# A change to a kernel

A Trainium2 kernel in raw Bass for eight cores. Each change is traced through the code before it is run; then its result is given, and at the end why.

## The inputs

From the reference program:

~~~python
D_MODEL = 2048
BATCH = 4
SEQ = 4096
DEPTH = 1
POOL_WIDTH = D_MODEL // 2
POOL_WINDOWS = (2, 4, 8, 16)
N_POOL_GROUPS = len(POOL_WINDOWS)
POOL_GROUP = POOL_WIDTH // N_POOL_GROUPS
CONV_WIDTH = D_MODEL // 2
CONV_KERNEL = 31
D_FF = ((8 * D_MODEL // 3 + 255) // 256) * 256
N_BRANCHES = 2
IN_WIDTH = POOL_WIDTH + 2 * CONV_WIDTH + N_BRANCHES * D_MODEL
FFN_RESIDUAL_WEIGHT = 0.5
EPS = 1e-6
kernel_name = "gated_pool_conformer_macaron_block"
def setup_inputs(seed: int = 0) -> dict:
    key = jax.random.key(seed)
    ks = jax.random.split(key, 24)
    f32 = jnp.float32
    def nrm(k, shape, fan_in, scale=1.0):
        return (jax.random.normal(k, shape, f32) * (scale * fan_in ** -0.5)).astype(f32)
    def gain(k, shape):
        return (1.0 + 0.02 * jax.random.normal(k, shape, f32)).astype(f32)
    L = DEPTH
    return {
        "x": jax.random.normal(ks[0], (BATCH, SEQ, D_MODEL), f32),
        "ffn1_norm": gain(ks[1], (L, D_MODEL)),
        "ffn1_w_in": nrm(ks[2], (L, D_MODEL, 2 * D_FF), D_MODEL),
        "ffn1_w_out": nrm(ks[3], (L, D_FF, D_MODEL), D_FF),
        "mix_norm": gain(ks[4], (L, D_MODEL)),
        "w_in": nrm(ks[5], (L, D_MODEL, IN_WIDTH), D_MODEL),
        "b_in": (0.02 * jax.random.normal(ks[6], (L, IN_WIDTH), f32)).astype(f32),
        "pool_w_grp": nrm(ks[7], (L, N_POOL_GROUPS, POOL_GROUP, POOL_GROUP), POOL_GROUP),
        "pool_scale": gain(ks[8], (L, POOL_WIDTH)),
        "pool_w_proj": nrm(ks[9], (L, POOL_WIDTH, D_MODEL), POOL_WIDTH),
        "conv_dw": nrm(ks[10], (L, CONV_KERNEL, CONV_WIDTH), CONV_KERNEL),
        "conv_b": (0.02 * jax.random.normal(ks[11], (L, CONV_WIDTH), f32)).astype(f32),
        "conv_ln_g": gain(ks[12], (L, CONV_WIDTH)),
        "conv_ln_b": (0.02 * jax.random.normal(ks[13], (L, CONV_WIDTH), f32)).astype(f32),
        "conv_w_proj": nrm(ks[14], (L, CONV_WIDTH, D_MODEL), CONV_WIDTH),
        "w_out": nrm(ks[15], (L, D_MODEL, D_MODEL), D_MODEL),
        "ffn2_norm": gain(ks[16], (L, D_MODEL)),
        "ffn2_w_in": nrm(ks[17], (L, D_MODEL, 2 * D_FF), D_MODEL),
        "ffn2_w_out": nrm(ks[18], (L, D_FF, D_MODEL), D_FF),
        "final_norm": gain(ks[19], (D_MODEL,)),
    }
~~~

## The kernel

This version passes the check below. Parts that the changes do not touch are left out, as marked.

~~~python
from contextlib import ExitStack
import numpy as np
import concourse.bass as bass
import concourse.mybir as mybir
from concourse.bass_utils import run_bass_kernel_spmd
F32 = mybir.dt.float32
BF16 = mybir.dt.bfloat16
AF = mybir.ActivationFunctionType
ALU = mybir.AluOpType
D = 2048
DFF = 5632
NKD = D // 128
NKF = DFF // 128
SEQ = 4096
BATCH = 4
TOK_CORE = 2048
T = 1024
HALO = 32
WCOL = T + HALO
NT = TOK_CORE // T
POOLW = 1024
CONVW = 1024
KCONV = 31
INW = POOLW + 2 * CONVW + 2 * D
EPS = 1e-6
RING = 4
NBANK = 8
PE, ACT, DVE, POOL, SP = "tensor", "scalar", "vector", "gpsimd", "sync"
ENGS = (PE, ACT, DVE, POOL, SP)
# ... lines 30 to 32 left out
C_NF = C_N3 + NKD
C_BIN = C_NF + NKD
C_PSC = C_BIN + INW // 128
C_CVB = C_PSC + 8
C_LNG = C_CVB + 8
C_LNB = C_LNG + 8
C_CVK = C_LNB + 8
C_MASK = C_CVK + 8 * KCONV
C_EPS = C_MASK + 1
C_INVC = C_EPS + 1
NCST = C_INVC + 4 * HALO
class Buf:
    __slots__ = ("name", "w", "r")
    def __init__(self, name):
        self.name = name
        self.w = None
        self.r = []
class Prog:
    def __init__(self, nc, stack, dry=False):
        self.nc = nc
        self.stack = stack
        self.dry = dry
        self.q = {e: [] for e in ENGS}
        self.sems = {}
        self.cnt = {}
        self.seen = {e: {} for e in ENGS}
        for e in ENGS:
            self.newsem(e)
        self.n_ops = 0
    def newsem(self, key):
        if not self.dry:
            self.sems[key] = self.stack.enter_context(self.nc.semaphore("s_" + str(key)))
        self.cnt[key] = 0
        return key
    def _deps(self, eng, reads, writes):
        need = {}
        def add(tok, raw):
            if tok is None:
                return
            key, val, teng = tok
            if teng == eng and key == eng and eng == PE:
                return
            if need.get(key, 0) < val:
                need[key] = val
# ... lines 77 to 83 left out
        for key, val in need.items():
# ... lines 85 to 87 left out
        return out
    def op(self, eng, fn, reads=(), writes=(), semkey=None, incval=1):
        if self.dry:
            return None
        waits = self._deps(eng, reads, writes)
        key = semkey if semkey is not None else eng
        self.cnt[key] += incval
        tok = (key, self.cnt[key], eng)
        sems = self.sems
        sem = sems[key]
        def emit(e, waits=waits, fn=fn, sem=sem, incval=incval):
            for k, v in waits:
                e.wait_ge(sems[k], v)
            fn(e).then_inc(sem, incval)
        self.q[eng].append(emit)
        self.n_ops += 1
        for b in writes:
            b.w = tok
            b.r = []
        for b in reads:
            b.r.append(tok)
        return tok
    def wait_for(self, eng, bufs):
        if self.dry:
            return
        waits = self._deps(eng, bufs, ())
        sems = self.sems
        def emit(e, waits=waits):
            for k, v in waits:
                e.wait_ge(sems[k], v)
        self.q[eng].append(emit)
    def emit_all(self):
        with self.nc.Block() as block:
            for ename in ENGS:
                lst = self.q[ename]
                if not lst:
                    continue
                def body(e, lst=lst):
                    for f in lst:
                        f(e)
                getattr(block, ename)(body)
THIRDS = [(0, 352), (352, 704), (704, 1056)]
HALVES = [(32, 544), (544, 1056)]
PG = 528
NPG = NKF
class WStream:
    def __init__(self, P, ring):
        self.P = P
        self.ring = ring
        self.n = 0
        self.bufs = [Buf(f"ring{i}") for i in range(RING)]
        self.semk = [P.newsem(f"ring{i}") for i in range(RING)]
        self.early = []
    def get(self, wt, k0, nk, c0, gate=()):
        if self.early:
            return self.early.pop(0)
        s = self.n % RING
        self.n += 1
        src = wt[k0 * 128:(k0 + nk) * 128, c0:c0 + 256].rearrange("(kc p) c -> p kc c", p=128)
        dst = self.ring[s]
        self.P.op(POOL, lambda e, dst=dst, src=src, nk=nk: e.dma_start(out=dst[:, 0:nk, :], in_=src),
                  reads=list(gate), writes=[self.bufs[s]], semkey=self.semk[s], incval=16)
        return s
def emit_program(nc, st, dr):
    P = Prog(nc, st)
    def sb(name, shape, dt):
        return st.enter_context(nc.sbuf_tensor(name, shape, dt))
    H = sb("H", [128, NKD, WCOL], BF16)
    BIG = sb("BIG", [128, NPG * PG], F32)
    SG = sb("SG", [128, 8 * PG], F32)
    CST = sb("CST", [128, NCST], F32)
    ONES = sb("ONES", [128, 128], F32)
    NTMP = 4
    TMP = [sb(f"TMP{i}", [128, WCOL], F32) for i in range(NTMP)]
    RS = sb("RS", [128, WCOL], F32)
    ACC = sb("ACC", [128, WCOL], F32)
    ACC2 = sb("ACC2", [128, WCOL], F32)
    GH = sb("GH", [128, 8, HALO], F32)
    UH = sb("UH", [128, 8, 16], F32)
    ring = [sb(f"ring{i}", [128, 16, 256], BF16) for i in range(RING)]
    banks = [st.enter_context(nc.psum_tensor(f"bank{i}", [128, 512], F32)) for i in range(NBANK)]
    W = WStream(P, ring)
    ACTB = BIG[:].bitcast(BF16).rearrange("p (c w) -> p c w", w=WCOL)
    GC = BIG[:, 0:20 * PG].rearrange("p (c w) -> p c w", w=WCOL)
    SGBF = SG[:].bitcast(BF16).rearrange("p (c w) -> p c w", w=WCOL)
    XS = SG[:].rearrange("p (c w) -> p c w", w=WCOL)
    XHV = H[:].rearrange("p c w -> p (c w)").bitcast(F32).rearrange("p (c w) -> p c w", w=WCOL)
    BIGX = BIG[:].rearrange("p (c w) -> p c w", w=WCOL)
# ... lines 176 to 179 left out
    b_CST, b_ONES = Buf("CST"), Buf("ONES")
    SEGB = [0, 352, 368, 512, 544, 704, 880, 1024, 1056]
    b_RSs = [Buf(f"RS{q}") for q in range(len(SEGB) - 1)]
    b_ACCs = [Buf(f"ACCs{q}") for q in range(len(SEGB) - 1)]
    b_ACC2, b_GH, b_UH = Buf("ACC2"), Buf("GH"), Buf("UH")
    b_ACC = b_ACCs
    b_bank = [Buf(f"bank{i}") for i in range(NBANK)]
    def seg(bufs, lo, hi):
        return [b for q, b in enumerate(bufs) if SEGB[q] < hi and SEGB[q + 1] > lo]
    def rsb(lo, hi):
        return seg(b_RSs, lo, hi)
    def gcb(s):
        return [pg[2 * s], pg[2 * s + 1]]
    def xsb(s):
        return [sgp[2 * s], sgp[2 * s + 1]]
    def merged(j):
        return ACTB[:, 20 + j, :]
    def pld(j):
        return ACTB[:, 36 + j, :]
    def sgb(j):
        return SGBF[:, j, :] if j < 8 else ACTB[:, 28 + j, :]
    def sgb_b(j):
        return [sgp[j]] if j < 8 else [pg[28 + j]]
    def uslot(s):
        return BIG[:, (20 + 4 * s) * PG:(24 + 4 * s) * PG].rearrange("p (c w) -> p c w", w=WCOL)
    def uslot_b(s):
        return pg[20 + 4 * s:24 + 4 * s]
    def ptile(s):
        return BIG[:, (28 + 4 * s) * PG:(32 + 4 * s) * PG].rearrange("p (c w) -> p c w", w=WCOL)
    def ptile_b(s):
        return pg[28 + 4 * s:32 + 4 * s]
    CNPG = [12, 13, 14, 15, 16, 17, 18, 19]
    CSLOT = [8, 9, 0, 1, 2, 3, 4, 5]
    state = {"bank": 0, "tmp": 0, "pe": 0.0, "tm": (0.0, 0.0)}
    held = set()
    def nbank():
        i = state["bank"]
        while i in held:
            i = (i + 1) % NBANK
        state["bank"] = (i + 1) % NBANK
        return i
    def ntmp():
        i = state["tmp"]
        state["tmp"] = (i + 1) % NTMP
        return i
    def cst(c):
        return CST[:, c:c + 1]
    def tl(pieces, i):
        if len(pieces) == 3:
            return pieces[i]
        return (i * 528, i * 528 + 512)
    def tlb(t, pieces, i):
        if len(pieces) == 3:
            return b_T[t][2 * i:2 * i + 2]
        return b_T[t][3 * i:3 * i + 3]
    P.op(SP, lambda e: e.dma_start(out=CST[:], in_=dr["cst"]), writes=[b_CST], semkey=P.newsem("cload"), incval=16)
    P.op(DVE, lambda e: e.memset(ONES[:], 1.0), writes=[b_ONES])
    xT, outT = dr["xT"], dr["outT"]
    dx = {k: [Buf(f"{k}_{j}") for j in range(NKD)] for k in ("x2", "x3", "x4")}
    b_out = [Buf(f"out{j}") for j in range(NKD)]
    sem_slot = {}
    def slot_sem(kind, s):
        if (kind, s) not in sem_slot:
            sem_slot[(kind, s)] = P.newsem(f"{kind}{s}")
        return sem_slot[(kind, s)]
    def load(dst, dst_b, src, src_b, key):
        P.op(SP, lambda e: e.dma_start(out=dst, in_=src), reads=src_b, writes=dst_b, semkey=key, incval=16)
    def rows(t, j):
        return t[j * 128:(j + 1) * 128, :]
    def mm_group(dsts, s, kb, nk, nkc, m, rhs, pieces):
        def mm(e):
            ins = None
            for kc in range(nk):
                k = kb + kc
                for (lo, hi), d in zip(pieces, dsts):
                    ins = e.matmul(banks[d][:, 0:hi - lo], ring[s][:, kc, m * 128:(m + 1) * 128], rhs(k)[:, lo:hi],
                                   start=(k == 0), stop=(k == nkc - 1))
            return ins
        return mm
    def proj(wt, nkc, c0, rhs, rb, pieces, stream=False, order=None, mid=None):
        dst = [[nbank() for _ in pieces] for m in range(2)]
        step = sum(max(hi - lo, 60) / 2400.0 + 0.0022 for lo, hi in pieces)
        for kb in range(0, nkc, 16):
            nk = min(16, nkc - kb)
            s = W.get(wt, kb, nk, c0)
            if stream:
                ks = order if order is not None else list(range(nk))
                for q, kc in enumerate(ks):
                    def mm(e, s=s, kc=kc, q=q):
                        ins = None
                        for m in range(2):
                            for (lo, hi), d in zip(pieces, dst[m]):
                                ins = e.matmul(banks[d][:, 0:hi - lo], ring[s][:, kc, m * 128:(m + 1) * 128],
                                               rhs(kc)[:, lo:hi], start=(q == 0), stop=(q == nkc - 1))
                        return ins
                    P.op(PE, mm, reads=[W.bufs[s]] + rb(kc), writes=[b_bank[d] for m in range(2) for d in dst[m]])
                    if mid is not None and q in mid:
                        mid[q](dst)
                state["pe"] += 2 * nk * step
                state["tm"] = (state["pe"], state["pe"])
            else:
                deps = [b for k in range(kb, kb + nk) for b in rb(k)]
                tm = []
                for m in range(2):
                    P.op(PE, mm_group(dst[m], s, kb, nk, nkc, m, rhs, pieces), reads=[W.bufs[s]] + deps,
                         writes=[b_bank[d] for d in dst[m]])
                    state["pe"] += nk * step
                    tm.append(state["pe"])
                state["tm"] = tuple(tm)
        return dst
    def rhs_H(k):
        return H[:, k, :]
    def hb(k):
        return [b_H[k]]
    class Finish:
        def __init__(self, acc, b_acc, n, dst, b_dst, lo0):
            self.acc, self.b_acc, self.n, self.dst, self.b_dst, self.lo0 = acc, b_acc, n, dst, b_dst, lo0
            self.at = []
        def mm(self, lo, hi, bnk, off):
            P.op(PE, lambda e: e.matmul(banks[bnk][:, off:off + hi - lo], ONES[:], self.acc[:, lo:hi],
                                        start=True, stop=True),
                 reads=self.b_acc + [b_ONES], writes=[b_bank[bnk]])
            self.at.append((lo, hi, bnk, off))
        def main(self):
            if self.lo0 == 0:
                pcs = [(0, 512), (512, 1024)]
            else:
                pcs = HALVES
            for lo, hi in pcs:
                self.mm(lo, hi, nbank(), 0)
        def rest(self, bnk):
            if self.lo0 == 0:
                self.mm(1024, 1056, bnk, 352)
        def root(self, p0, p1):
            cuts = [0, 352, 512, 704, 1024, 1056] if self.lo0 == 0 else [32, 288, 544, 800, 1056]
            for lo, hi in zip(cuts, cuts[1:]) if p0 == self.lo0 else ():
                a, z, bnk, off = next(q for q in self.at if q[0] <= lo and hi <= q[1])
                b_d = seg(self.b_dst, lo, hi)
                P.op(ACT, lambda e, lo=lo, hi=hi, bnk=bnk, o=off + lo - a: e.activation(
                    out=self.dst[:, lo:hi], in_=banks[bnk][:, o:o + hi - lo], func=AF.Sqrt, bias=cst(C_EPS),
                    scale=1.0 / self.n), reads=[b_bank[bnk], b_CST], writes=b_d + ([b_bank[bnk]] if off else []))
            for lo, hi in zip(cuts, cuts[1:]):
                if lo < p0 or hi > p1:
                    continue
                b_d = seg(self.b_dst, lo, hi)
                P.op(DVE, lambda e, lo=lo, hi=hi: e.reciprocal(out=self.dst[:, lo:hi], in_=self.dst[:, lo:hi]),
                     reads=b_d, writes=b_d)
    def stats_rs(acc, b_acc, lo):
        f = Finish(acc, b_acc, D, RS, b_RSs, lo)
        return {11: lambda dst: f.main(), 15: lambda dst: f.rest(dst[0][0])}, f.root
    class Stats:
        def __init__(self, acc, b_acc, lo, cg):
            self.acc, self.b_acc, self.lo, self.cg = acc, b_acc, lo, cg
            self.k = 0
            self.first = None
            self.pend = []
        def flush(self):
# ... lines 337 to 350 left out
            self.pend = []
        def feed(self, j, x, xb, h_dve=False):
            lo = self.lo
            n = WCOL - lo
            t = ntmp()
            P.op(ACT, lambda e: e.activation(out=TMP[t][:, 0:n], in_=x[:, lo:WCOL], func=AF.Square),
                 reads=xb, writes=b_T[t])
            if self.cg is not None:
                cg = self.cg + j
                if h_dve:
                    P.op(DVE, lambda e: e.tensor_scalar(out=H[:, j, lo:WCOL], in0=x[:, lo:WCOL], scalar1=cst(cg),
                                                        scalar2=None, op0=ALU.mult),
                         reads=xb + [b_CST], writes=[b_H[j]])
                else:
                    P.op(ACT, lambda e: e.activation(out=H[:, j, lo:WCOL], in_=x[:, lo:WCOL], func=AF.Copy,
                                                     scale=cst(cg)), reads=xb + [b_CST], writes=[b_H[j]])
            self.pend.append(t)
    def ffn_in(w_in, pieces, stats0, hooks):
        for b in range(NKF // 2):
            dg = proj(w_in, NKD, b * 256, rhs_H, hb, pieces, stream=(b == 0), mid=stats0[0] if b == 0 else None)
            ts = [ntmp(), ntmp()]
            if b == 0:
                work = [(m, i) for i in range(len(pieces)) for m in range(2)]
            else:
                work = [(m, i) for m in range(2) for i in range(len(pieces))]
            for m, i in work:
                lo, hi = pieces[i]
                if b == 0 and m == 0:
                    stats0[1](lo, hi)
                a, z = tl(pieces, i)
                t = ts[m]
                tb = tlb(t, pieces, i)
                P.op(DVE, lambda e, t=t, a=a, z=z, lo=lo, hi=hi, d=dg[m][i]: e.tensor_tensor(
                    out=TMP[t][:, a:z], in0=banks[d][:, 0:hi - lo], in1=RS[:, lo:hi], op=ALU.mult),
                    reads=[b_bank[dg[m][i]]] + rsb(lo, hi), writes=tb)
                P.op(ACT, lambda e, t=t, a=a, z=z: e.activation(out=TMP[t][:, a:z], in_=TMP[t][:, a:z], func=AF.Silu),
                     reads=tb, writes=tb)
            du = proj(w_in, NKD, DFF + b * 256, rhs_H, hb, pieces)
            for m in range(2):
                for i in range(len(pieces)):
                    lo, hi = pieces[i]
                    a, z = tl(pieces, i)
                    t = ts[m]
                    tb = tlb(t, pieces, i)
                    P.op(DVE, lambda e, t=t, a=a, z=z, lo=lo, hi=hi, d=du[m][i]: e.tensor_tensor(
                        out=TMP[t][:, a:z], in0=banks[d][:, 0:hi - lo], in1=TMP[t][:, a:z], op=ALU.mult),
                        reads=[b_bank[du[m][i]]] + tb, writes=tb)
                for i in range(len(pieces)):
                    lo, hi = pieces[i]
                    a, z = tl(pieces, i)
                    t = ts[m]
                    tb = tlb(t, pieces, i)
                    j = 2 * b + m
                    P.op(DVE, lambda e, t=t, a=a, z=z, lo=lo, hi=hi, j=j: e.tensor_tensor(
                        out=ACTB[:, j, lo:hi], in0=TMP[t][:, a:z], in1=RS[:, lo:hi], op=ALU.mult),
                        reads=tb + rsb(lo, hi), writes=[pg[j]])
            if b in hooks:
                hooks[b]()
    def out_stage(wt, nkc, rhs, rb, pieces, scale, home, x_load, x_store, stats, side=None, ahead=4, stream=False):
        lo = pieces[0][0]
        for cb in range(NKD // 2):
            dy = proj(wt, nkc, cb * 256, rhs, rb, pieces, stream=stream and cb == 0)
            stats.flush()
            for m in range(2):
                j = 2 * cb + m
                x, xb, _ = home(j)
                for i, (a, z) in enumerate(pieces):
                    P.op(DVE, lambda e, x=x, a=a, z=z, d=dy[m][i]: e.scalar_tensor_tensor(
                        out=x[:, a:z], in0=banks[d][:, 0:z - a], scalar=scale, in1=x[:, a:z],
                        op0=ALU.mult, op1=ALU.add), reads=[b_bank[dy[m][i]]] + xb, writes=xb)
                stats.feed(j, x, xb)
            for m in range(2):
                x_store(2 * cb + m)
            for m in range(2):
                if 2 * cb + m + ahead < NKD:
                    x_load(2 * cb + m + ahead)
            if side is not None:
                side(cb)
        stats.flush()
    def store_to(name, home, lo=HALO):
        def f(j):
            x, xb, key = home(j)
            P.op(SP, lambda e: e.dma_start(out=rows(dr[name], j)[:, lo:WCOL], in_=x[:, lo:WCOL]), reads=xb,
                 writes=[dx[name][j]], semkey=slot_sem("st_", key), incval=16)
        return f
    def load_from(name, home, lo=HALO):
        def f(j):
            x, xb, key = home(j)
            load(x[:, lo:WCOL], xb, rows(dr[name], j)[:, lo:WCOL], [dx[name][j]], slot_sem("ld_", key))
        return f
    def load_input(ti, home, late=()):
        def f(j):
            x, xb, key = home(j)
            if ti == 0:
                load(x[:, 0:WCOL], xb, xT[j * 128:(j + 1) * 128, 0:WCOL], list(late), slot_sem("ld_", key))
            else:
                c0 = HALO + ti * T
                load(x[:, HALO:WCOL], xb, xT[j * 128:(j + 1) * 128, c0:c0 + T], [], slot_sem("ld_", key))
        return f
    def home4(j):
        s = j % 4
        return XS[:, s, :], xsb(s), f"xs{s}"
    def home2(base):
        def f(j):
            s = base + j % 2
            return XS[:, s, :], xsb(s), f"xs{s}"
        return f
    def home_last(j):
        if 4 <= j < 12:
            c = j - 4
            return XHV[:, c, :], [b_H[2 * c], b_H[2 * c + 1]], f"xh{c}"
        if j < 4:
            x, xb = [(RS[:], b_RSs), (ACC2[:], [b_ACC2]), (TMP[2][:], b_T[2]), (TMP[3][:], b_T[3])][j]
            return x, xb, f"xl{j}"
        s = j % 4
        return XS[:, s, :], xsb(s), f"xs{s}"
    def home_big(j):
        return BIGX[:, j, :], [pg[2 * j], pg[2 * j + 1]], f"xb{j}"
    def home_x2(j):
        if j >= 12:
            return home4(j)
        return BIGX[:, 10 + j, :], [pg[20 + 2 * j], pg[21 + 2 * j]], f"xb{10 + j}"
    def mixer(ti, pieces, stats0):
        first = ti == 0
        lo0 = pieces[0][0]
        cv = {"n": 0, "ready": 0, "t": 0.0}
        state["pe"] = 0.0
        def conv_op():
            q = cv["n"]
            cv["n"] += 1
            pr, r = divmod(q, 2 * KCONV)
            i, jj = divmod(r, 2)
            j = 2 * pr + jj
            g, c = GC[:, j, :], GC[:, CSLOT[j], :]
            gb, cb_ = gcb(j), gcb(CSLOT[j])
            if i == 0:
                P.op(DVE, lambda e: e.tensor_scalar(
                    out=c[:, HALO:WCOL], in0=g[:, 2:2 + T], scalar1=cst(C_CVK + j * KCONV), scalar2=cst(C_CVB + j),
                    op0=ALU.mult, op1=ALU.add), reads=gb + [b_CST], writes=cb_)
            else:
                P.op(DVE, lambda e: e.scalar_tensor_tensor(
                    out=c[:, HALO:WCOL], in0=g[:, 2 + i:2 + i + T], scalar=cst(C_CVK + j * KCONV + i),
                    in1=c[:, HALO:WCOL], op0=ALU.mult, op1=ALU.add), reads=gb + cb_ + [b_CST], writes=cb_)
        def until(t):
            while cv["n"] < 2 * KCONV * cv["ready"] and cv["t"] + 1.3 <= t + 0.6:
                conv_op()
                cv["t"] += 1.3
            cv["t"] = max(cv["t"], t)
        def dve(cost, t):
            until(t)
            cv["t"] += cost
        def sig(b_out, out, d, n, cbias):
            P.op(ACT, lambda e: e.activation(out=out, in_=banks[d][:, 0:n], func=AF.Sigmoid, bias=cst(cbias)),
                 reads=[b_bank[d], b_CST], writes=b_out)
# ... lines 505 to 507 left out
        ORD = [12, 13, 14, 15] + list(range(12))
        for b in range(4):
# ... lines 510 to 512 left out
            if b == 0:
                cv["t"] = state["pe"] + 2.0
                work = [(m, i) for i in range(len(pieces)) for m in range(2)]
            else:
                work = [(m, i) for m in range(2) for i in range(len(pieces))]
            for m, i in work:
                j = 2 * b + m
                lo, hi = pieces[i]
                if b == 0 and m == 0:
                    stats0[1](lo, hi)
                if b < 2:
                    dve(0.66, tm[m])
                    P.op(DVE, lambda e, j=j, lo=lo, hi=hi, d=da[m][i]: e.tensor_tensor(
                        out=GC[:, j, lo:hi], in0=banks[d][:, 0:hi - lo], in1=RS[:, lo:hi], op=ALU.mult),
                        reads=[b_bank[da[m][i]]] + rsb(lo, hi), writes=gcb(j))
                else:
                    P.op(ACT, lambda e, j=j, lo=lo, hi=hi, d=da[m][i]: e.activation(
                        out=GC[:, j, lo:hi], in_=banks[d][:, 0:hi - lo], func=AF.Identity, bias=cst(C_BIN + 8 + j)),
                        reads=[b_bank[da[m][i]], b_CST], writes=gcb(j))
            dg = proj(dr["w_in"], NKD, POOLW + CONVW + b * 256, rhs_H, hb, pieces, stream=(b == 1),
                      order=ORD if b == 1 else None)
            tm = state["tm"]
            def normalise(ks):
                for k in ks:
                    x, xb, _ = home_x2(k)
                    dve(1.28, tm[0] - 13.0)
                    P.op(DVE, lambda e, x=x, k=k: e.scalar_tensor_tensor(
                        out=H[:, k, lo0:WCOL], in0=x[:, lo0:WCOL], scalar=cst(C_N2 + k), in1=RS[:, lo0:WCOL],
                        op0=ALU.mult, op1=ALU.mult), reads=xb + rsb(lo0, WCOL) + [b_CST], writes=[b_H[k]])
# ... lines 542 to 583 left out
        def pool_windows(gi, t0):
# ... lines 585 to 601 left out
            PL = ACTB[:, 36 + j0:38 + j0, :]
# ... lines 603 to 618 left out
        def pool_mix(gi):
            j0 = 2 * gi
            wt = dr["pool_w_grp"]
            dm = proj(wt[gi * 256:(gi + 1) * 256, :], 2, 0, lambda k: pld(j0 + k), lambda k: [pg[36 + j0 + k]], HALVES)
            for m in range(2):
                for i, (lo, hi) in enumerate(HALVES):
                    P.op(ACT, lambda e, m=m, lo=lo, hi=hi, d=dm[m][i]: e.activation(
                        out=pld(j0 + m)[:, lo:hi], in_=banks[d][:, 0:hi - lo], func=AF.Copy, scale=cst(C_PSC + j0 + m)),
                        reads=[b_bank[dm[m][i]], b_CST], writes=[pg[36 + j0 + m]])
# ... lines 628 to 650 left out
        def gate_a(cb):
            dga = proj(dr["w_in"], NKD, POOLW + 2 * CONVW + cb * 256, rhs_H, hb, HALVES)
            ts = [ntmp(), ntmp()]
            for m in range(2):
                j = 2 * cb + m
                for i, (lo, hi) in enumerate(HALVES):
                    a, z = tl(HALVES, i)
                    sig(tlb(ts[m], HALVES, i), TMP[ts[m]][:, a:z], dga[m][i], hi - lo, C_BIN + 24 + j)
            return ts
        ts_next = gate_a(0)
        pool_mix(3)
        for cb in range(8):
# ... lines 663 to 675 left out
        bk = None
        def cc(j):
            return GC[:, CSLOT[j], :]
        def ccb(j):
            return gcb(CSLOT[j])
        def mean_mm(js):
            for i, (lo, hi) in enumerate(HALVES):
                for j in js:
                    src, srcb = (ACC, b_ACCs) if j < 0 else (cc(j), ccb(j))
                    P.op(PE, lambda e, j=j, lo=lo, hi=hi, d=bk[i], src=src: e.matmul(
                        banks[d][:], ONES[:], src[:, lo:hi], start=(j < 0), stop=(j == 7)),
                         reads=srcb + [b_ONES], writes=[b_bank[bk[i]]])
        def presum(j):
            a, ab = (cc(0), ccb(0)) if j == 1 else (ACC, b_ACCs)
            P.op(POOL, lambda e: e.tensor_tensor(out=ACC[:, HALO:WCOL], in0=a[:, HALO:WCOL], in1=cc(j)[:, HALO:WCOL],
                                                 op=ALU.add), reads=ab + ccb(j), writes=b_ACCs)
        def gate_b(cb, m, dgb):
            j = 2 * cb + m
            for i, (lo, hi) in enumerate(HALVES):
                sig(sgb_b(j), sgb(j)[:, lo:hi], dgb[m][i], hi - lo, C_BIN + 40 + j)
        for cb in range(7):
            dgb = proj(dr["w_in"], NKD, POOLW + 2 * CONVW + D + cb * 256, rhs_H, hb, HALVES)
            for m in range(2):
                gate_b(cb, m, dgb)
            if cb == 4:
                until(1e9)
            if cb == 5:
                for j in range(1, 6):
                    presum(j)
        assert cv["n"] == 8 * KCONV
        bk = [nbank(), nbank()]
        held.update(bk)
        mean_mm((-1, 6, 7))
        sq = [nbank(), nbank()]
        held.update(sq)
        b_ch = [[Buf(f"lnc{j}_{i}") for i in range(2)] for j in range(8)]
        s_gb = W.get(dr["w_in"], 0, NKD, POOLW + 2 * CONVW + D + 7 * 256)
        s_bb = [W.get(dr["conv_w_proj"], 0, 8, q * 256) for q in range(3)]
        dgb = [[nbank() for _ in HALVES] for m in range(2)]
        def gb7(m):
            P.op(PE, mm_group(dgb[m], s_gb, 0, NKD, NKD, m, rhs_H, HALVES),
                 reads=[W.bufs[s_gb]] + b_H, writes=[b_bank[d] for d in dgb[m]])
        def centre(i):
            lo, hi = HALVES[i]
            for j in range(8):
                P.op(DVE, lambda e, j=j: e.scalar_tensor_tensor(
                    out=cc(j)[:, lo:hi], in0=banks[bk[i]][:], scalar=-1.0 / CONVW, in1=cc(j)[:, lo:hi],
                    op0=ALU.mult, op1=ALU.add), reads=[b_bank[bk[i]]] + ccb(j), writes=[b_ch[j][i]])
        tsq = []
        def square(i, j):
            lo, hi = HALVES[i]
            if j % 2 == 0:
                tsq.append(ntmp())
            t = tsq[-1]
            a, z = tl(HALVES, j % 2)
            tb = tlb(t, HALVES, j % 2)
            P.op(ACT, lambda e: e.activation(out=TMP[t][:, a:z], in_=cc(j)[:, lo:hi], func=AF.Square),
                 reads=[b_ch[j][i]], writes=tb)
            return t, a, z, tb
        def pairs(at):
            for j in range(0, 8, 2):
                (t, a, z, tb), (t2, a2, z2, tb2) = at[j], at[j + 1]
                P.op(POOL, lambda e, t=t, a=a, z=z, t2=t2, a2=a2, z2=z2: e.tensor_tensor(
                    out=TMP[t][:, a:z], in0=TMP[t][:, a:z], in1=TMP[t2][:, a2:z2], op=ALU.add), reads=tb + tb2, writes=tb)
        def sumsq(i, at):
            for j in range(0, 8, 2):
                t, a, z, tb = at[j]
                P.op(PE, lambda e, t=t, a=a, z=z, j=j: e.matmul(banks[sq[i]][:], ONES[:], TMP[t][:, a:z],
                                                               start=(j == 0), stop=(j == 6)),
                     reads=tb + [b_ONES], writes=[b_bank[sq[i]]])
        def root_act(i):
            lo, hi = HALVES[i]
            for lo in (lo, lo + 256):
                P.op(ACT, lambda e, lo=lo, o=lo - HALVES[i][0]: e.activation(
                    out=ACC[:, lo:lo + 256], in_=banks[sq[i]][:, o:o + 256], func=AF.Sqrt, bias=cst(C_EPS),
                    scale=1.0 / CONVW), reads=[b_bank[sq[i]], b_CST], writes=seg(b_ACCs, lo, lo + 256))
        def scale(i):
            lo, hi = HALVES[i]
            for q in (lo, lo + 256):
                b_d = seg(b_ACCs, q, q + 256)
                P.op(DVE, lambda e, q=q: e.reciprocal(out=ACC[:, q:q + 256], in_=ACC[:, q:q + 256]), reads=b_d, writes=b_d)
            for j in range(8):
                P.op(DVE, lambda e, j=j: e.tensor_tensor(out=cc(j)[:, lo:hi], in0=cc(j)[:, lo:hi], in1=ACC[:, lo:hi],
                                                         op=ALU.mult),
                     reads=[b_ch[j][i]] + seg(b_ACCs, lo, hi), writes=[b_ch[j][i]])
        CNV = [ACTB[:, 12 + j, :] for j in range(4)]
        CNV += [ACC2[:].bitcast(BF16)[:, q * WCOL:(q + 1) * WCOL] for q in range(2)]
        CNV += [RS[:].bitcast(BF16)[:, q * WCOL:(q + 1) * WCOL] for q in range(2)]
        b_own = [[pg[12 + j]] for j in range(4)] + [[b_ACC2]] * 2 + [b_RSs] * 2
        b_cn = [[Buf(f"cn{j}_{i}") for i in range(2)] for j in range(8)]
        def silu(i):
            lo, hi = HALVES[i]
            for j in range(8):
                P.op(ACT, lambda e, j=j: e.activation(out=CNV[j][:, lo:hi], in_=cc(j)[:, lo:hi], func=AF.Silu,
                                                      bias=cst(C_LNB + j), scale=cst(C_LNG + j)),
                     reads=[b_ch[j][i], b_CST] + ccb(j), writes=[b_cn[j][i]] + (b_own[j] if i == 0 and j in (0, 1, 2, 3, 4, 6) else []))
# ... lines 772 to 775 left out
        centre(1)
        gate_b(7, 0, dgb)
        sumsq(0, at0)
        at1 = [square(1, j) for j in range(8)]
        pairs(at1)
        gb7(1)
        root_act(0)
        scale(0)
        silu(0)
        sumsq(1, at1)
        root_act(1)
        scale(1)
        silu(1)
        gate_b(7, 1, dgb)
        held.clear()
        def bb_mm(s, cb, i, m):
            lo, hi = HALVES[i]
            d = nbank()
            def mm(e):
                ins = None
                for k in range(8):
                    ins = e.matmul(banks[d][:], ring[s][:, k, m * 128:(m + 1) * 128], CNV[k][:, lo:hi],
                                   start=(k == 0), stop=(k == 7))
                return ins
            P.op(PE, mm, reads=[W.bufs[s]] + [b_cn[k][i] for k in range(8)] + cn_all, writes=[b_bank[d]])
            return d
        def bb_out(cb, i, m, d):
            lo, hi = HALVES[i]
            j = 2 * cb + m
            t = ntmp()
            a, z = tl(HALVES, i)
            tb = tlb(t, HALVES, i)
            P.op(DVE, lambda e: e.tensor_tensor(out=TMP[t][:, a:z], in0=banks[d][:], in1=sgb(j)[:, lo:hi], op=ALU.mult),
                 reads=[b_bank[d]] + sgb_b(j), writes=tb)
            P.op(DVE, lambda e: e.tensor_tensor(out=merged(j)[:, lo:hi], in0=TMP[t][:, a:z], in1=merged(j)[:, lo:hi],
                                                op=ALU.add), reads=tb + [pg[20 + j]], writes=[pg[20 + j]])
        cn_all = [b for q in (0, 1, 2, 3) for b in [pg[12 + q]]] + [b_ACC2] + b_RSs
        for c0 in (0, 4):
            ss = (s_bb if c0 == 0 else []) + [W.get(dr["conv_w_proj"], 0, 8, (c0 + q) * 256)
                                              for q in range(3 if c0 == 0 else 0, 4)]
            order = [(q, i, m) for i in range(2) for q in range(4) for m in range(2)] if c0 == 0 else \
                [(q, i, m) for q in range(4) for m in range(2) for i in range(2)]
            for q, i, m in order:
                bb_out(c0 + q, i, m, bb_mm(ss[q], c0 + q, i, m))
        ld = load_from("x2", home4)
        for j in range(4):
            ld(j)
        sx = Stats(ACC, b_ACC, HALO, C_N3)
        out_stage(dr["w_out"], NKD, merged, lambda k: [pg[20 + k]], HALVES, 1.0, home4, ld, store_to("x3", home4), sx,
                  stream=True)
    def acts(k):
        return ACTB[:, k, :]
    def acts_b(k):
        return [pg[k]]
    def last_out(wt, ti):
        PA, PB = (HALO, 704), (704, WCOL)
# ... lines 832 to 836 left out
        def otmp():
            t = cnt["t"]
            cnt["t"] = 1 - t
            return t
# ... lines 841 to 852 left out
        def evict(j, ps, lo, hi, d):
            x, xb, _ = home_last(j)
            P.op(DVE, lambda e: e.scalar_tensor_tensor(
                out=x[:, lo:hi], in0=banks[d][:, 0:hi - lo], scalar=0.5, in1=x[:, lo:hi], op0=ALU.mult, op1=ALU.add),
                reads=[b_bank[d]] + xb, writes=[b_x[j][p] for p in ps])
        def square(j, ps, lo, hi):
            x = home_last(j)[0]
            t = otmp()
            P.op(ACT, lambda e: e.activation(out=TMP[t][:, lo:hi], in_=x[:, lo:hi], func=AF.Square),
                 reads=[b_x[j][p] for p in ps], writes=b_T[t])
            pend.append((t, lo, hi, ps))
        for cb in range(6):
# ... lines 865 to 871 left out
        add_up()
        def products(slots, pieces, mid=None):
            dst = [[nbank() for _ in pieces] for m in range(2)]
            for q, (s, kb, nk) in enumerate(slots):
                deps = [b for k in range(kb, kb + nk) for b in acts_b(k)]
                for m in range(2):
                    P.op(PE, mm_group(dst[m], s, kb, nk, NKF, m, acts, pieces), reads=[W.bufs[s]] + deps,
                         writes=[b_bank[d] for d in dst[m]])
                if mid is not None and q == 0:
                    mid()
            return dst
        def fetch(cb):
            return [(W.get(wt, kb, min(16, NKF - kb), cb * 256), kb, min(16, NKF - kb)) for kb in range(0, NKF, 16)]
        def settle(cb, p, dst, pieces):
            for m in range(2):
                j = 2 * cb + m
                for i, (a, z) in enumerate(pieces):
                    evict(j, (p,), a, z, dst[m][i])
                square(j, (p,), *part[p])
                add_up()
        def sums(pieces):
            at = []
            for lo, hi in pieces:
                d = nbank()
                P.op(PE, lambda e, lo=lo, hi=hi, d=d: e.matmul(banks[d][:, 0:hi - lo], ONES[:], ACC[:, lo:hi],
                                                               start=True, stop=True),
                     reads=seg(b_ACCs, lo, hi) + [b_ONES], writes=[b_bank[d]])
                at.append(d)
            return at
        def finish(p, pieces, at):
            for (lo, hi), d in zip(pieces, at):
                P.op(ACT, lambda e, lo=lo, hi=hi, d=d: e.activation(
                    out=ACC[:, lo:hi], in_=banks[d][:, 0:hi - lo], func=AF.Sqrt, bias=cst(C_EPS), scale=1.0 / D),
                    reads=[b_bank[d], b_CST], writes=seg(b_ACCs, lo, hi))
            for lo, hi in pieces:
                P.op(DVE, lambda e, lo=lo, hi=hi: e.reciprocal(out=ACC[:, lo:hi], in_=ACC[:, lo:hi]),
                     reads=seg(b_ACCs, lo, hi), writes=seg(b_ACCs, lo, hi))
            lo, hi = part[p]
            for j in range(NKD):
                x = home_last(j)[0]
                P.op(DVE, lambda e, x=x, j=j: e.scalar_tensor_tensor(
                    out=x[:, lo:hi], in0=x[:, lo:hi], scalar=cst(C_NF + j), in1=ACC[:, lo:hi],
                    op0=ALU.mult, op1=ALU.mult), reads=[b_x[j][p]] + seg(b_ACCs, lo, hi) + [b_CST], writes=[b_x[j][p]])
                ob = Buf(f"outl{j}_{p}")
                b_last.append(ob)
                P.op(SP, lambda e, x=x, j=j: e.dma_start(
                    out=outT[j * 128:(j + 1) * 128, ti * T + lo - HALO:ti * T + hi - HALO], in_=x[:, lo:hi]),
                    reads=[b_x[j][p]], writes=[ob], semkey=P.newsem(f"sl{j}_{p}"), incval=16)
# ... lines 920 to 930 left out
        s6 = fetch(6)
        d6b = products(s6, [PB])
        settle(6, 1, d6b, [PB])
        pb = [(704, 880), (880, WCOL)]
        finish(1, pb, sums(pb))
        P.wait_for(SP, b_last + b_out)
    early = [W.get(dr["ffn1_w_in"], 0, NKD, 0)]
    for j in range(NKD):
        load_input(0, home_big, [] if j < 2 else [W.bufs[0]])(j)
    early += [W.get(dr["ffn1_w_in"], 0, NKD, c0, home_big(NKD - 1)[1]) for c0 in (DFF, 256, DFF + 256)]
    W.early = early
    s0 = Stats(ACC2, [b_ACC2], 0, C_N1)
    for j in range(NKD):
        s0.feed(j, *home_big(j)[:2], h_dve=(j % 2 == 0))
        if j % 2 == 1:
            s0.flush()
    s0.flush()
    fin = None
    for ti in range(NT):
        last = ti == NT - 1
        pieces = THIRDS if ti == 0 else HALVES
        lo = pieces[0][0]
        hooks = {}
        if fin is not None:
            hooks[0] = fin[0]
            for q in range(NKD):
                hooks[1 + q] = (lambda q=q, fin=fin: fin[1](q))
        li = load_input(ti, home4, [pg[NKF - 12]])
        def pre(li=li):
            for j in range(4):
                li(j)
        hooks[NKF // 2 - 2] = pre
        ffn_in(dr["ffn1_w_in"], pieces, stats_rs(ACC2, [b_ACC2], lo), hooks)
        sx = Stats(ACC, b_ACC, lo, C_N2)
        out_stage(dr["ffn1_w_out"], NKF, acts, acts_b, pieces, 0.5, home4, li, store_to("x2", home4, lo), sx)
        mixer(ti, pieces, stats_rs(ACC, b_ACC, lo))
        hooks = {}
        st_in = stats_rs(ACC, b_ACC, HALO)
        if not last:
            hx = home2(0)
# ... lines 971 to 973 left out
            def pre(l3=l3, ln=ln):
                for j in range(2):
                    l3(j)
                for j in range(2):
                    ln(j)
# ... lines 979 to 982 left out
            def side(cb, sn=sn, ln=ln, hn=hn):
                sn.flush()
                for m in range(2):
                    sn.feed(2 * cb + m, *hn(2 * cb + m)[:2])
                for m in range(2):
                    if 2 * cb + m + 2 < NKD:
                        ln(2 * cb + m + 2)
                if cb == 7:
                    sn.flush()
            out_stage(dr["ffn2_w_out"], NKF, acts, acts_b, HALVES, 0.5, hx, l3, store_to("x4", hx), sf, side=side, ahead=2)
            l4 = load_from("x4", home4)
            def fin_a(l4=l4):
                f = Finish(ACC, b_ACC, D, ACC, b_ACC, HALO)
                f.main()
                f.root(HALO, WCOL)
                for j in range(4):
                    l4(j)
            def fin_b(j, ti=ti, l4=l4):
                x, xb, key = home4(j)
                P.op(DVE, lambda e: e.scalar_tensor_tensor(
                    out=x[:, HALO:WCOL], in0=x[:, HALO:WCOL], scalar=cst(C_NF + j), in1=ACC[:, HALO:WCOL],
                    op0=ALU.mult, op1=ALU.mult), reads=xb + b_ACC + [b_CST], writes=xb)
                P.op(SP, lambda e: e.dma_start(out=outT[j * 128:(j + 1) * 128, ti * T:(ti + 1) * T], in_=x[:, HALO:WCOL]),
                     reads=xb, writes=[b_out[j]], semkey=slot_sem("so_", key), incval=16)
                if j + 4 < NKD:
                    l4(j + 4)
# ... lines 1009 to 1011 left out
            def pre(l3=l3):
                for j in range(12, NKD):
                    l3(j)
# ... lines 1015 to 1021 left out
def build_nc():
    nc = bass.Bass("TRN2", target_bir_lowering=False)
    ntok = NT * T
    dr = {}
    def din(name, shape):
        dr[name] = nc.dram_tensor(name, list(shape), F32, kind="ExternalInput").ap()
# ... lines 1028 to 1038 left out
    dr["outT"] = nc.dram_tensor("outT", [D, ntok], F32, kind="ExternalOutput").ap()
    for k in ("x2", "x3", "x4"):
        dr[k] = nc.dram_tensor(k, [D, WCOL], F32, kind="Internal").ap()
# ... lines 1042 to 1046 left out
    def put(col, vec):
        n = vec.shape[0] // 128
        c[:, col:col + n] = vec.reshape(n, 128).T
# ... lines 1050 to 1084 left out
    cst = {True: pack_consts(small, True), False: pack_consts(small, False)}
# ... lines 1086 to 1098 left out
_NC_CACHE = {}
# ... lines 1100 to 1111 left out
~~~

## The check

Each version is built for the chip and then run in the instruction-level simulator with its race detector on. The run must end, and the outputs must be finite and agree with the reference within bounds. A version can fail by a data race, a semaphore race, a deadlock, NaN or inf, wrong values, a read of memory that it has not written, or a refusal by the build. The simulator fills memory that was never written with NaN and refuses most reads of bytes that still belong to an earlier tile.

## Change 1, to the kernel above

~~~diff
--- before.py
+++ after.py
@@ -242,8 +242,8 @@
         if (kind, s) not in sem_slot:
             sem_slot[(kind, s)] = P.newsem(f"{kind}{s}")
         return sem_slot[(kind, s)]
-    def load(dst, dst_b, src, src_b, key):
-        P.op(SP, lambda e: e.dma_start(out=dst, in_=src), reads=src_b, writes=dst_b, semkey=key, incval=16)
+    def load(dst, dst_b, src, src_b, key, eng=SP):
+        P.op(eng, lambda e: e.dma_start(out=dst, in_=src), reads=src_b, writes=dst_b, semkey=key, incval=16)
     def rows(t, j):
         return t[j * 128:(j + 1) * 128, :]
     def mm_group(dsts, s, kb, nk, nkc, m, rhs, pieces):
@@ -295,6 +295,7 @@
         def __init__(self, acc, b_acc, n, dst, b_dst, lo0):
             self.acc, self.b_acc, self.n, self.dst, self.b_dst, self.lo0 = acc, b_acc, n, dst, b_dst, lo0
             self.at = []
+            self.cuts = [0, 352, 512, 704, 1024, 1056] if lo0 == 0 else [32, 288, 544, 800, 1056]
         def mm(self, lo, hi, bnk, off):
             P.op(PE, lambda e: e.matmul(banks[bnk][:, off:off + hi - lo], ONES[:], self.acc[:, lo:hi],
                                         start=True, stop=True),
@@ -307,26 +308,23 @@
                 pcs = HALVES
             for lo, hi in pcs:
                 self.mm(lo, hi, nbank(), 0)
-        def rest(self, bnk):
+        def rest(self):
             if self.lo0 == 0:
-                self.mm(1024, 1056, bnk, 352)
-        def root(self, p0, p1):
-            cuts = [0, 352, 512, 704, 1024, 1056] if self.lo0 == 0 else [32, 288, 544, 800, 1056]
-            for lo, hi in zip(cuts, cuts[1:]) if p0 == self.lo0 else ():
+                self.mm(1024, 1056, self.at[0][2], 0)
+        def roots(self, tail):
+            for lo, hi in zip(self.cuts, self.cuts[1:]):
+                if (lo >= 1024) != tail:
+                    continue
                 a, z, bnk, off = next(q for q in self.at if q[0] <= lo and hi <= q[1])
                 b_d = seg(self.b_dst, lo, hi)
                 P.op(ACT, lambda e, lo=lo, hi=hi, bnk=bnk, o=off + lo - a: e.activation(
                     out=self.dst[:, lo:hi], in_=banks[bnk][:, o:o + hi - lo], func=AF.Sqrt, bias=cst(C_EPS),
-                    scale=1.0 / self.n), reads=[b_bank[bnk], b_CST], writes=b_d + ([b_bank[bnk]] if off else []))
-            for lo, hi in zip(cuts, cuts[1:]):
-                if lo < p0 or hi > p1:
-                    continue
-                b_d = seg(self.b_dst, lo, hi)
+                    scale=1.0 / self.n), reads=[b_bank[bnk], b_CST], writes=b_d)
                 P.op(DVE, lambda e, lo=lo, hi=hi: e.reciprocal(out=self.dst[:, lo:hi], in_=self.dst[:, lo:hi]),
                      reads=b_d, writes=b_d)
-    def stats_rs(acc, b_acc, lo):
+    def stats_rs(acc, b_acc, lo, q=6):
         f = Finish(acc, b_acc, D, RS, b_RSs, lo)
-        return {11: lambda dst: f.main(), 15: lambda dst: f.rest(dst[0][0])}, f.root
+        return {q: lambda dst: (f.main(), f.roots(False)), q + 3: lambda dst: (f.rest(), f.roots(True))}, None
     class Stats:
         def __init__(self, acc, b_acc, lo, cg):
             self.acc, self.b_acc, self.lo, self.cg = acc, b_acc, lo, cg
@@ -375,8 +373,6 @@
                 work = [(m, i) for m in range(2) for i in range(len(pieces))]
             for m, i in work:
                 lo, hi = pieces[i]
-                if b == 0 and m == 0:
-                    stats0[1](lo, hi)
                 a, z = tl(pieces, i)
                 t = ts[m]
                 tb = tlb(t, pieces, i)
@@ -438,11 +434,11 @@
             x, xb, key = home(j)
             load(x[:, lo:WCOL], xb, rows(dr[name], j)[:, lo:WCOL], [dx[name][j]], slot_sem("ld_", key))
         return f
-    def load_input(ti, home, late=()):
+    def load_input(ti, home, late=(), eng=SP):
         def f(j):
             x, xb, key = home(j)
             if ti == 0:
-                load(x[:, 0:WCOL], xb, xT[j * 128:(j + 1) * 128, 0:WCOL], list(late), slot_sem("ld_", key))
+                load(x[:, 0:WCOL], xb, xT[j * 128:(j + 1) * 128, 0:WCOL], list(late), slot_sem("lp_" if eng == POOL else "ld_", key), eng)
             else:
                 c0 = HALO + ti * T
                 load(x[:, HALO:WCOL], xb, xT[j * 128:(j + 1) * 128, c0:c0 + T], [], slot_sem("ld_", key))
@@ -475,8 +471,18 @@
         lo0 = pieces[0][0]
         cv = {"n": 0, "ready": 0, "t": 0.0}
         state["pe"] = 0.0
+        def chunk_sum(j):
+            a, ab = (GC[:, CSLOT[0], :], gcb(CSLOT[0])) if j == 1 else (ACC, b_ACCs)
+            P.op(DVE, lambda e: e.tensor_tensor(out=ACC[:, HALO:WCOL], in0=a[:, HALO:WCOL],
+                                                in1=GC[:, CSLOT[j], HALO:WCOL], op=ALU.add),
+                 reads=ab + gcb(CSLOT[j]), writes=b_ACCs)
+            cv["t"] += 1.25
         def conv_op():
             q = cv["n"]
+            if q % (2 * KCONV) == 4 and q > 4:
+                for j in range(q // KCONV - 2, q // KCONV):
+                    if j > 0:
+                        chunk_sum(j)
             cv["n"] += 1
             pr, r = divmod(q, 2 * KCONV)
             i, jj = divmod(r, 2)
@@ -484,9 +490,9 @@
             g, c = GC[:, j, :], GC[:, CSLOT[j], :]
             gb, cb_ = gcb(j), gcb(CSLOT[j])
             if i == 0:
-                P.op(DVE, lambda e: e.tensor_scalar(
-                    out=c[:, HALO:WCOL], in0=g[:, 2:2 + T], scalar1=cst(C_CVK + j * KCONV), scalar2=cst(C_CVB + j),
-                    op0=ALU.mult, op1=ALU.add), reads=gb + [b_CST], writes=cb_)
+                P.op(ACT, lambda e: e.activation(
+                    out=c[:, HALO:WCOL], in_=g[:, 2:2 + T], func=AF.Identity, scale=cst(C_CVK + j * KCONV),
+                    bias=cst(C_CVB + j)), reads=gb + [b_CST], writes=cb_)
             else:
                 P.op(DVE, lambda e: e.scalar_tensor_tensor(
                     out=c[:, HALO:WCOL], in0=g[:, 2 + i:2 + i + T], scalar=cst(C_CVK + j * KCONV + i),
@@ -518,8 +524,6 @@
             for m, i in work:
                 j = 2 * b + m
                 lo, hi = pieces[i]
-                if b == 0 and m == 0:
-                    stats0[1](lo, hi)
                 if b < 2:
                     dve(0.66, tm[m])
                     P.op(DVE, lambda e, j=j, lo=lo, hi=hi, d=da[m][i]: e.tensor_tensor(
@@ -685,10 +689,6 @@
                     P.op(PE, lambda e, j=j, lo=lo, hi=hi, d=bk[i], src=src: e.matmul(
                         banks[d][:], ONES[:], src[:, lo:hi], start=(j < 0), stop=(j == 7)),
                          reads=srcb + [b_ONES], writes=[b_bank[bk[i]]])
-        def presum(j):
-            a, ab = (cc(0), ccb(0)) if j == 1 else (ACC, b_ACCs)
-            P.op(POOL, lambda e: e.tensor_tensor(out=ACC[:, HALO:WCOL], in0=a[:, HALO:WCOL], in1=cc(j)[:, HALO:WCOL],
-                                                 op=ALU.add), reads=ab + ccb(j), writes=b_ACCs)
         def gate_b(cb, m, dgb):
             j = 2 * cb + m
             for i, (lo, hi) in enumerate(HALVES):
@@ -697,15 +697,13 @@
             dgb = proj(dr["w_in"], NKD, POOLW + 2 * CONVW + D + cb * 256, rhs_H, hb, HALVES)
             for m in range(2):
                 gate_b(cb, m, dgb)
-            if cb == 4:
+            if cb == 5:
                 until(1e9)
-            if cb == 5:
-                for j in range(1, 6):
-                    presum(j)
+                bk = [nbank(), nbank()]
+                held.update(bk)
+                mean_mm((-1,))
         assert cv["n"] == 8 * KCONV
-        bk = [nbank(), nbank()]
-        held.update(bk)
-        mean_mm((-1, 6, 7))
+        mean_mm((6, 7))
         sq = [nbank(), nbank()]
         held.update(sq)
         b_ch = [[Buf(f"lnc{j}_{i}") for i in range(2)] for j in range(8)]
@@ -781,12 +779,12 @@
         gb7(1)
         root_act(0)
         scale(0)
+        gate_b(7, 1, dgb)
+        sumsq(1, at1)
         silu(0)
-        sumsq(1, at1)
         root_act(1)
         scale(1)
         silu(1)
-        gate_b(7, 1, dgb)
         held.clear()
         def bb_mm(s, cb, i, m):
             lo, hi = HALVES[i]
@@ -815,8 +813,23 @@
                                               for q in range(3 if c0 == 0 else 0, 4)]
             order = [(q, i, m) for i in range(2) for q in range(4) for m in range(2)] if c0 == 0 else \
                 [(q, i, m) for q in range(4) for m in range(2) for i in range(2)]
+            for g in ((0, 1), (2, 3)) if c0 == 0 else ():
+                lo, hi = HALVES[0]
+                qm = [(q, m) for q in g for m in range(2)]
+                ds = [nbank() for _ in qm]
+                for k in range(8):
+                    def mm(e, k=k, ss=ss, qm=qm, ds=ds, lo=lo, hi=hi):
+                        ins = None
+                        for (q, m), d in zip(qm, ds):
+                            ins = e.matmul(banks[d][:], ring[ss[q]][:, k, m * 128:(m + 1) * 128], CNV[k][:, lo:hi],
+                                           start=(k == 0), stop=(k == 7))
+                        return ins
+                    P.op(PE, mm, reads=[W.bufs[ss[q]] for q in g] + [b_cn[k][0]] + b_own[k], writes=[b_bank[d] for d in ds])
+                for (q, m), d in zip(qm, ds):
+                    bb_out(q, 0, m, d)
             for q, i, m in order:
-                bb_out(c0 + q, i, m, bb_mm(ss[q], c0 + q, i, m))
+                if c0 > 0 or i > 0:
+                    bb_out(c0 + q, i, m, bb_mm(ss[q], c0 + q, i, m))
         ld = load_from("x2", home4)
         for j in range(4):
             ld(j)
@@ -934,11 +947,10 @@
         pb = [(704, 880), (880, WCOL)]
         finish(1, pb, sums(pb))
         P.wait_for(SP, b_last + b_out)
-    early = [W.get(dr["ffn1_w_in"], 0, NKD, 0)]
+    W.early = [W.get(dr["ffn1_w_in"], 0, NKD, 0)]
+    ld0 = load_input(0, home_big, eng=POOL)
     for j in range(NKD):
-        load_input(0, home_big, [] if j < 2 else [W.bufs[0]])(j)
-    early += [W.get(dr["ffn1_w_in"], 0, NKD, c0, home_big(NKD - 1)[1]) for c0 in (DFF, 256, DFF + 256)]
-    W.early = early
+        ld0(j)
     s0 = Stats(ACC2, [b_ACC2], 0, C_N1)
     for j in range(NKD):
         s0.feed(j, *home_big(j)[:2], h_dve=(j % 2 == 0))
@@ -960,7 +972,7 @@
             for j in range(4):
                 li(j)
         hooks[NKF // 2 - 2] = pre
-        ffn_in(dr["ffn1_w_in"], pieces, stats_rs(ACC2, [b_ACC2], lo), hooks)
+        ffn_in(dr["ffn1_w_in"], pieces, stats_rs(ACC2, [b_ACC2], lo, 11 if ti == 0 else 6), hooks)
         sx = Stats(ACC, b_ACC, lo, C_N2)
         out_stage(dr["ffn1_w_out"], NKF, acts, acts_b, pieces, 0.5, home4, li, store_to("x2", home4, lo), sx)
         mixer(ti, pieces, stats_rs(ACC, b_ACC, lo))
@@ -994,7 +1006,7 @@
             def fin_a(l4=l4):
                 f = Finish(ACC, b_ACC, D, ACC, b_ACC, HALO)
                 f.main()
-                f.root(HALO, WCOL)
+                f.roots(False)
                 for j in range(4):
                     l4(j)
             def fin_b(j, ti=ti, l4=l4):
~~~

### Trace

1. Hunks, in order.
 - `load`/`load_input`: a queue argument `eng` and a semaphore key `lp_` for POOL.
 - `Finish`: `cuts` stored in the object. `rest` reuses bank `self.at[0][2]` at offset 0. `root` becomes `roots(tail)`.
 - `stats_rs`: hooks at q and q+3 (6/9, or 11/14 for the first FFN), second item `None`. The calls `stats0[1]` go.
 - `conv_op`: tap 0 moves from DVE to ACT. `chunk_sum` on DVE accumulates in `ACC`; `presum` on POOL goes.
 - `bk` is taken at cb 5 with `mean_mm((-1,))`, then `mean_mm((6, 7))` after the loop.
 - `gate_b(7, 1)` and `sumsq(1)` come before `silu(0)`.
 - For the first half, the first four projection blocks run k by k, in two groups over four banks each.
 - Start-up: one early weight tile, x loads on POOL. `fin_a` calls `roots(False)`.

2. POOL loads. `xT` is F32 and `BIG` is F32, so nothing is cast, and the Trainium skill allows plain copies from the GpSimd queue. Could one semaphore serve two queues? The key is `"lp_" if eng == POOL`, giving `lp_xb0` to `lp_xb15`, each incremented once by 16. Later loads by SP use `ld_...`. A later writer of the same page takes the `lp_` token from `b.w`. Sixteen new keys at most join roughly a hundred: 5 engines, 4 ring, 1 constant, 32 `sl`, and the slot keys of load, store and output. They fit in the 256 on the core, of which some are reserved, so this closes.

3. Early weights. `W.early` holds slot 0 for column 0. The first `proj` pops it. The next `get` has n=1 and fetches DFF into slot 1, then 256 into slot 2. That is the order of use, and no wrong slot is popped. The removed gates only delayed transfers; the loads still write `xb`, and `feed` reads `xb`.

4. Can the new queues deadlock? `op` builds waits only from tokens of operations already issued in Python, and each engine emits in that order. Every wait points backwards in one total order, so moving tap 0 to ACT or x to POOL cannot make a cycle.

5. `Finish` with lo0=0. `main` appends (0,512,b0,0) and (512,1024,b1,0). `roots(False)` takes cuts 0-352 and 352-512 in b0, 512-704 and 704-1024 in b1. `rest` at q+3 appends (1024,1056,b0,0), a matmul with start=True over b0. Does it destroy sums not yet read? The two ACT reads of b0 are in `b_bank[b0].r`, so PE waits for them. `roots(True)` takes lo=1024: the first two entries end at 1024 and fail `hi <= q[1]`, the third matches, and ACT reads columns 0 to 32. The dropped bank write served offset 352 in a product bank; b0 holds no product.

6. With lo0=32 the cuts 32, 288, 544, 800 lie in the two halves, all with lo below 1024, so `roots(False)` covers everything. `rest` and `roots(True)` do nothing. `fin_a` also has HALO, so it needs no tail. There dst is ACC itself: both sums read ACC on PE before Sqrt writes it, and those reads are recorded against all `b_ACCs`.

7. Banks at the hook. THIRDS takes 6 for dst, and `main` takes the other 2 cyclically. HALVES takes 4 plus 2. No hook bank is an open product bank, so start=True, which clears bits across the bank by the Trainium skill's PSUM page, hurts no group.

8. Is the statistic complete at q=6? `out_stage` ends in `stats.flush()` before `mixer` or the next `ffn_in`. The hook's PE matmul waits on `b_acc`; its position only changes where PE stalls. RS is written earlier than before, but earlier RS readers are tracked by `b_RSs`, and the consumers come after `proj` returns, with `rsb(lo, hi)` in their reads. The mixer's own `proj` call is among lines left out; it must pass `stats0[0]`, since `rest` formerly came only by that way.

9. Tap 0 on ACT: func Identity with [P,1] scale and bias computes func(scale*in+bias), which equals g*w0+b. The range is `g[:, 2:2+T]`, as before. For j=2 the output slot is 0, the input of j=0. `cb_` is written, so ACT waits on the DVE reads of slot 0, all issued at q below 62. Tap 1 reads `cb_` and waits for ACT.

10. `chunk_sum` trips: q=66 gives range(0, 2), so j=1 does slot 8 + slot 9 into ACC. q=128 gives range(2, 4), and q=190 gives range(4, 6). At q=190 channels 4 and 5 ended at q=185. Slots 8, 9, 0, 1, 2, 3 carry finished convolutions. q=4 is excluded, and total q is 248, so nothing fires after. ACC holds channels 0 to 5 exactly.

11. Is ACC free from q=66? The old `presum` wrote it only at cb 5. Printed ACC users in the mixer outside `chunk_sum` are the statistics sums in block 0, `mean_mm`, and later `root_act`, `scale` and the closing `Stats`. Block 0's sums are emitted during its `proj`, long before q=66, and their reads are ordered. A scratch use of ACC inside the left-out part of `pool_windows`, between q=66 and q=190, would spoil the sum. No printed line shows one, so this remains a residual risk rather than a finding.

12. Mean: at cb 5 `until(1e9)` drains the convolution because all pairs are ready, then `bk` is held. `mean_mm((-1,))` starts both banks. `proj` for cb 6 takes 4 of the 6 free banks. `mean_mm((6, 7))` accumulates with start False and stop at 7. Only these matmuls touch the banks, so the bits stay set. Then `sq` takes 2 and `dgb` the remaining 4: 2+2+4=8, and `nbank` never loops for ever. `bk` is assigned in `mixer` itself, which the closure sees.

13. Reordered tail. `gate_b(7, 1, dgb)` follows `gb7(1)`. It writes `sgb(15)`, page 43, formerly `pld(7)`; page buffers order that. `sumsq(1)` follows `pairs(at1)` and precedes any new `ntmp`. `root_act(0)` writes ACC after the PE read of ACC at cb 5, tracked through `b_ACCs`.

14. k-by-k blocks: `held.clear()` has run. g=(0,1) takes four distinct banks, each started at k=0 and stopped at k=7; the next g takes the other four. Reads are `b_cn[k][0]`, written by `silu(0)`, plus `b_own[k]`. For k=5 that is `[b_ACC2]` and for k=7 `b_RSs`, so later overwrites of these still wait. `silu(1)` touches other columns. Slot `ss[3]` reuses the gate slot after both `gb7` calls. `bb_out` gets cb=q, right for c0=0. The remaining loop skips i=0 only when c0=0: 8 blocks by k and 8 old ones cover both halves.

15. Weighing: no printed fault was found. The riskiest new access is the tail sum written over bank `self.at[0][2]` while its roots are pending. It is closed by `reads=[b_bank[bnk], b_CST]` on the Sqrt and `writes=[b_bank[bnk]]` on the matmul. The one open point is ACC's longer life across unprinted `pool_windows` lines. The forecast is a pass.

Verdict before the run: it passes the check (chance of passing: 87 in 100).

### Result

The version passed the check. It also gave the right result on a Trainium2 chip.

## Why change 1 passed

A near version failed with a data race:

~~~text
RaceCondition: Single-core race (core 0)
READ(ring2) without proper synchronization with prior op WRITE(ring2) that updates s_ring2 to 448, but this READ only waited on s_ring2 >= 432. The prior op is SDMA packets on SWDGE queue 0 (qPoolDynamic) engines 0,1,2,3,4,5,6,7,8,9,10,11,12,13,14,15 (#126 on engine 0).
Prior Instruction I-34131 :  PL DMACopy out=[dt.bfloat16@ring2_set:[[4096, 128], [256, 8], [1, 256]]] in=[dt.float32@conv_w_proj_set+512:[[2048, 128], [262144, 8], [1, 256]]] queue=qPoolDynamic mode=Copy oob_is_err=True cce_op=AluOpType.bypass single_packet=False ant_dge_precooked=False  update:S[s_ring2]+=16
[cut]
~~~

From that version to this one:

~~~diff
--- before.py
+++ after.py
@@ -819,5 +819,5 @@
                 ds = [nbank() for _ in qm]
                 for k in range(8):
-                    def mm(e, k=k):
+                    def mm(e, k=k, ss=ss, qm=qm, ds=ds, lo=lo, hi=hi):
                         ins = None
                         for (q, m), d in zip(qm, ds):
~~~

The version holds because each deferred matmul keeps the values of its own trip. `op` only queues `emit`, and `fn(e)` runs later in `emit_all`; the waits are fixed when `op` is called. In the k-by-k block, `qm` and `ds` change between g=(0,1) and g=(2,3). `def mm(e, k=k, ss=ss, qm=qm, ds=ds, lo=lo, hi=hi)` freezes them.

The near version froze only `k`. At emission, the first group's `mm` sees the last `qm`, q = 2 and 3, and the last `ds`. Its waits still come from `reads=[W.bufs[ss[q]] for q in g]`, slots of q = 0 and 1. The message fits: the prior write to `ring2` is `conv_w_proj_set+512`, which is q = 2 since 2 * 256 = 512. It raises `s_ring2` to 448, one load of 16 above the 432 waited for. The reader is not named; it is likely a matmul of the first group.

Late `ss` alone changes no slot: four `get` calls per list on a ring of `RING = 4` give the same slots again. Late `ds` would also send the first group's products to the second group's banks (not run separately).

The deciding rule comes from the code: a queued closure must use the values its recorded waits were computed from. The message confirms the missing wait.

The trace in hindsight. The forecast was right, but no step tested how the queued functions bind their variables. Step 14 came nearest: it checked banks, slots and read lists of the k-by-k blocks as if the values of `ds` and `qm` at the `op` call were those used at emission, and never cited the defaults that make this so. Step 15 therefore named another access as the riskiest.

Step 5 is false in "the first two entries end at 1024": they end at 512 and 1024. The lookup still reaches the third entry.

Step 8 rested on the unprinted `proj` call, and step 11 on unprinted `pool_windows` lines. The pass settles both doubts for this version, and the chip run gave the right result. The `chunk_sum` trips at 66, 128 and 190 hold.

To carry over. When a change queues closures in a loop for later emission, check that every loop-varying name in the body is bound at definition, and that the waits were recorded from those same values.
